# A change to a kernel

A Trainium2 kernel in raw Bass. Each change is traced through the code before it is run; then its result is given, and at the end why.

## The inputs

From the reference program:

~~~python
D_MODEL = 1024
BATCH = 1
SEQ = 512
DEPTH = 1
CHUNK = 64
D_CONV = 1024
CONV_WIDTH = 3
HEAD_DIM = 64
N_HEADS = 16
D_ATT = N_HEADS * HEAD_DIM
Q_BLOCK = 128
N_GROUPS = 4
EXPERTS_PER_GROUP = 8
N_EXPERTS = N_GROUPS * EXPERTS_PER_GROUP
TOP_K = 2
D_EXPERT = 512
MOE_BLOCK = 256
EPS = 1e-6
SPLITS = (D_CONV, D_CONV, D_CONV, D_ATT, D_ATT, D_ATT, N_HEADS, D_MODEL, D_MODEL)
D_IN_PROJ = sum(SPLITS)
DEPTH_2 = 2
RMS_EPS = 1e-6
M_HEADS = 4
M_HEAD_DIM = D_MODEL // 4
M_WIDTH = M_HEADS * M_HEAD_DIM
CONV_K = 4
P_GROUPS = 4
P_WINDOWS = (2, 4, 8, 16)
P_GROUP_DIM = D_MODEL // 4
P_WIDTH = P_GROUPS * P_GROUP_DIM
A_IN = 3 * M_WIDTH + 2 * M_HEADS + 2 * P_WIDTH
A_OUT_IN = M_WIDTH + P_WIDTH
C_HEADS = 8
QK_NOPE = 128
QK_ROPE = 64
QK_HEAD = QK_NOPE + QK_ROPE
V_HEAD = 128
Q_LORA = 384
KV_LORA = 256
C_WIDTH = C_HEADS * V_HEAD
C_IN = Q_LORA + KV_LORA + QK_ROPE + C_WIDTH
ROPE_THETA = 10000.0
N_A = (DEPTH_2 + 1) // 2
N_C = DEPTH_2 // 2
_drawn_inputs = setup_inputs
def setup_inputs(seed=0):
    out = dict(first_inputs(seed))
    for name, value in second_inputs(seed + 1).items():
        if name != "x":
            out[name + "_2"] = value
    return out
def setup_inputs(seed=0):
    import zlib
    import numpy as np
    out = dict(_drawn_inputs(seed))
    spreads = {}
    factors = {'conv_b': 3.604,
     'a_norm_g_2': 2.745,
     'a_conv_b_2': 4.515,
     'a_head_norm_g_2': 7.774,
     'a_skip_2': 8.0,
     'c_norm_g_2': 8.0,
     'c_q_norm_g_2': 8.0,
     'c_kv_norm_g_2': 8.0,
     'c_qn_g_2': 8.0,
     'c_kn_g_2': 8.0}
    for name, (base, spread) in spreads.items():
        noise = np.random.default_rng([zlib.crc32(name.encode()), seed]).standard_normal(out[name].shape)
        drawn = base * np.exp(spread * noise) if base else spread * noise
        out[name] = __import__('jax').numpy.asarray(drawn.astype(out[name].dtype))
    for name, factor in factors.items():
        out[name] = (out[name] * factor).astype(out[name].dtype)
    return out
~~~

## The kernel

This version passes the check below. Parts that the changes do not touch are left out, as marked.

~~~python
from contextlib import ExitStack
import numpy as np
import concourse.bass as bass
from concourse import mybir
F32 = mybir.dt.float32
F32R = mybir.dt.float32r
BF16 = mybir.dt.bfloat16
I32 = mybir.dt.int32
ALU = mybir.AluOpType
ACT = mybir.ActivationFunctionType
AX_X = mybir.AxisListType.X
P = 128
SEQ = 512
D = 1024
TT = SEQ // P
KC = D // P
# ... lines 17 to 25 left out
TOPK = 2
OVF = SEQ * TOPK // CAP - 1
# ... lines 28 to 35 left out
QL, KVL = 384, 256
CIN = (QL + KVL + ROPE) // 2
HALF = ROPE // 2
LAST_KEYS = 10
C_SCALE = QKH ** -0.5
LO = 32
BASE = 16512
# ... lines 43 to 48 stand in the diff
C_ID, C_UP, C_ONE, C_CAUSAL, C_CAUSALT, C_BLOCK, C_IOTA, C_INVF, C_RCNT, C_BACK, C_ROW, C_SPARE, C_END = (
    0, 128, 256, 384, 512, 640, 768, 832, 864, 928, 936, 944, 945)
VECS = ["norm_mix_g", "conv_w0", "conv_w1", "conv_w2", "conv_b", "norm_ffn_g", "a_norm_g", "a_conv_w0",
        "a_conv_w1", "a_conv_w2", "a_conv_w3", "a_conv_b", "a_head_norm_g", "a_skip", "a_pool_scale", "c_norm_g"]
V_QN = len(VECS) * KC
V_KVN = V_QN + QL // P
V_QG = V_KVN + KVL // P
# ... lines 56 to 62 left out
def constants():
# ... lines 64 to 73 left out
    rows = np.arange(TOPK)[:, None] * SEQ + np.arange(TT)[None, :] * P
    c[:, C_ROW:C_SPARE] = rows.reshape(-1)[None, :] + r[:, None] + 1
    c[:, C_SPARE] = TOPK * SEQ + r + 1
# ... lines 77 to 84 left out
def head_steps():
    n, steps, before = H1 * TT, [], ("qk", 0)
    after = {("qk", j): ("qk", j + 1) if j == 6 else ("gatt", j // 2) if j % 2 else ("v1", (j + 1) // 2) for j in range(1, 7)}
    after |= {("v1", s): ("qk", 2 * s + 1) for s in range(4)} | {("gatt", s): ("qk", 2 * s + 2) for s in range(3)}
    after |= {("qk", 6): ("v1", 3), ("v1", 3): ("qk", 7), ("qk", 7): ("gatt", 3), ("gatt", 3): ("att_out", 0)}
    for w in range(KC):
# ... lines 91 to 103 left out
        weight = [1 if key[0] == "v1" else 2 for key, _ in groups]
        place = [(sum(weight[:k + 1]) * len(items) - 1) // sum(weight) for k in range(len(groups))]
        for e, item in enumerate(items):
# ... lines 107 to 109 left out
            for key, _ in here:
# ... lines 111 to 124 left out
def outputs_in_order():
    o = [("hT", 0, j) for j in range(KC)]
# ... lines 127 to 130 left out
    for i, _, done, _, pt, out in head_steps():
# ... lines 132 to 136 left out
    o += [("h2T", 1, TT - 1), ("logits", 0), ("ranks", 0), ("table", 0)]
    o += [("hT", 1, j) for j in range(KC)] + [("xm", j) for j in range(KC)]
# ... lines 139 to 164 left out
def banks_of(order):
    beside = {key for _, _, done, _, _, _ in head_steps() for key in done}
    used, place, turn, dense = [0] * 8, {}, 0, 0
    for key in order:
# ... lines 169 to 186 left out
        elif key[0] == "logits":
# ... lines 188 to 197 left out
def build_kernel(nc, t):
    with ExitStack() as ctx:
# ... lines 200 to 202 left out
            return at(name, list(shape), dt, A0 + i * BIG + extra)
        sems = {}
        def sem(name):
            if name not in sems:
                sems[name] = ctx.enter_context(nc.semaphore(name))
            return sems[name]
# ... lines 209 to 214 stand in the diff
        place = [MISC]
        def misc(name, shape, dt):
            size = int(np.prod(shape[1:])) * (2 if dt == BF16 else 4)
            x = at(name, shape, dt, place[0])
            place[0] += -(-size // 32) * 32
            return x
# ... lines 221 to 238 left out
        tok_w = misc("tok_w", [P, 2, TT], F32)
# ... lines 240 to 250 left out
        def temp(name, i, shape=(P, 512), dt=F32, extra=0):
            return at(name, list(shape), dt, T0 + i * 2048 + extra)
        ident = const[:, C_ID:C_UP]
        def vcol(name, j):
            i = VECS.index(name) * KC + j
            return vec[:, i:i + 1]
        x_tok = big("x_tok", 2, shape=(P, TT, D))
        hT_hi = [big("h1T_hi", 0, F32R), big("h2T_hi", 0, F32R), big("h3T_hi", 4, F32R)]
# ... lines 259 to 269 left out
        x1_tok = big("x1_tok", 6, shape=(P, TT, D))
# ... lines 271 to 290 left out
        junk2 = big("junk2", 5, shape=(P, D))
# ... lines 292 to 295 left out
        g_sb, u_sb = temp("g_sb", 4), temp("u_sb", 5)
        xT = temp("xT", 4, (P, KC, CAP))
        sg, hx = temp("sg", 6, (P, FC, CAP)), temp("hx", 6, (P, FC, CAP), extra=1024)
        hxs = temp("hxs", 7, (P, FC, 2 * CAP), F32R)
        y_low = temp("y_low", 8, (CAP, D))
        hxs_last = temp("hxs_last", 0, (P, FC, 2 * CAP), F32R)
        down_hi_last = big("down_hi_last", 3, F32R, (P, FC, D))
# ... lines 303 to 308 stand in the diff
        les2 = temp("les2", 2, (P, TT, EPG), extra=256)
        cand = temp("cand", 2, (P, TT, EPG), extra=512)
        one1 = temp("one1", 2, (P, TT, EPG), extra=768)
        one2 = temp("one2", 2, (P, TT, EPG), extra=1024)
        one_g = temp("one_g", 2, (P, TT, NG), extra=1280)
        cand_g = temp("cand_g", 2, (P, TT, NG), extra=1408)
        eg = temp("eg", 2, (P, TT, NG), extra=1536)
        wide = temp("wide", 3, (P, TT, NG, EPG))
        hot = temp("hot", 4, (P, TOPK, TT, NG, EPG))
        hots = temp("hots", 5, (P, TT, NG, EPG), BF16)
        novf, incl, first, ones_e = (temp(n, 5, (P, NE), extra=512 + 128 * i) for i, n in enumerate(("novf", "incl", "first", "ones_e")))
        hot_block = temp("hot_block", 6, (P, TOPK * TT, NBLK))
        hot_slot = temp("hot_slot", 7, (P, TOPK * TT, CAP))
# ... lines 322 to 327 left out
        y1_tok, y2_tok = big("y1_tok", 0, shape=(P, TT, D)), big("y2_tok", 1, shape=(P, TT, D))
        x2g_tok = big("x2g_tok", 7, shape=(P, TT, D))
# ... lines 330 to 390 left out
        y_dram = nc.dram_tensor("y_dram", (TOPK * SEQ + CAP, D), F32).ap()
# ... lines 392 to 419 left out
        for _, here, _, _, _, _ in head_steps():
            for key, _ in here:
# ... lines 422 to 432 left out
        slices1 = len(slices)
# ... lines 434 to 462 left out
        def ring_view(ring, n):
            _, parts, cols = slices[n]
            return ring[n % RINGS][:, 0:parts * cols].rearrange("p (c n) -> p c n", c=parts)
# ... lines 466 to 479 left out
        def bank_of(key):
            return bank[place_of[key][0]]
        def open_bank(pe, key):
# ... lines 483 to 485 left out
            return bank[b]
        def until_made(eng, key):
            eng.wait_ge(results, order[key] + 1)
            return bank_of(key)
        def until_taken(eng, key):
            b, n = place_of[key]
            eng.wait_ge(drained[b], n + 1)
        def took(ins, key):
            return ins.then_inc(drained[place_of[key][0]], 1)
        def gains_of(n):
            key = next(k for k, m in slice_no.items() if m == n)
            return [vcol("c_norm_g", 4 * key[2] + c) for c in range(slices[n][1])]
        plan = head_steps()
        in_pieces = {slice_no[key] for _, _, _, now, _, _ in plan for key, _ in now}
        def splits_before(n):
            return sum(PIECES if m in in_pieces else 1 for m in range(n))
        def landings(n):
            return sum(16 * (len(slices[m][0]) if isinstance(slices[m][0], tuple) else 1) for m in range(n % RINGS, n + 1, RINGS))
# ... lines 504 to 506 left out
        w_landed = [sem(f"w_landed{r}") for r in range(RINGS)]
        w_hi_made, w_lo_made = sem("w_hi_made"), sem("w_lo_made")
        loaded = sem("loaded")
# ... lines 510 to 512 left out
        ssq_made, var_made, root_made, normed = sem("ssq_made"), sem("var_made"), sem("root_made"), sem("normed")
# ... lines 514 to 532 left out
        turned_of = lambda x: turned[:, :].rearrange("p (c n) -> p c n", c=KC)[:, :, half_rows(x)]
# ... lines 534 to 543 left out
        moe_first = order[("hT", 1, 0)]
        def moe_drained(b):
            return len([key for key, (at_, _) in place_of.items() if at_ == b and order[key] < moe_first])
        @block.sync
        def _(sp):
            def load_slice(n):
                src, _, _ = slices[n]
                if n >= RINGS and n not in range(slices1, slices1 + RINGS):
# ... lines 552 to 556 left out
                if isinstance(src, tuple):
                    for b, part in enumerate(src):
                        sp.dma_start(ring_view(raw, n)[:, :, b * P:(b + 1) * P], part).then_inc(w_landed[n % RINGS], 16)
                else:
                    sp.dma_start(ring_view(raw, n), src).then_inc(w_landed[n % RINGS], 16)
# ... lines 562 to 579 left out
            for n in range(slices1):
# ... lines 581 to 584 left out
                if n == slice_no[("mix_out", 0, 0)]:
                    until_taken(sp, ("OT1", KC - 1))
                    sp.dma_start(x1_tok[:, :, :], x_v).then_inc(x_back, 16)
# ... lines 588 to 598 left out
            sp.wait_ge(results, order[("logits", 0)] + 1)
# ... lines 600 to 603 left out
            sp.dma_start(gfin[:, :], t["norm_final_g"].unsqueeze(0).to_broadcast([P, D])).then_inc(gfin_loaded, 16)
# ... lines 605 to 618 left out
            load_slice(slices1)
            load_slice(slices1 + 1)
            sp.wait_ge(down_done, NE - 1)
            load_slice(slices1 + 2)
            count, expert_of = over_values(sp)
            with sp.If(count > 0):
                with sp.Fori(0, OVF) as i:
                    with sp.If(count > i):
                        sp.wait_ge(sem("ovf_free"), i + 1)
                        e = expert_of(i)
                        sp.dma_start(ring_gate[0][:, :, :], gate_src(e)).then_inc(sem("ovf_gate"), 16)
                        sp.dma_start(ring_up[0][:, :, :], up_src(e)).then_inc(sem("ovf_up"), 16)
# ... lines 631 to 639 stand in the diff
            first3 = slice_no[("w_out2", 0, 0)]
            for n in range(slices1 + RINGS, n_slices):
                load_slice(n)
                if n == first3:
                    until_taken(sp, ("zp", KC - 1))
                    sp.wait_ge(x3_stored, 16 * TT)
# ... lines 646 to 655 left out
        def _(pool):
            steps = [0]
            def step(ins):
                steps[0] += 1
                ins.then_inc(pool_step, 1)
                pool.wait_ge(pool_step, steps[0])
# ... lines 662 to 670 left out
            for p in range(2):
# ... lines 672 to 674 left out
                pool.dma_start(y_dram[TOPK * SEQ:, :], ys[p][:, :]).then_inc(scattered, 16)
                pool.wait_ge(scattered, 16 * (p + 1))
            pool.wait_ge(h2_stored, 16 * TT)
            pool.wait_ge(results, order[("logits", 0)] + 1)
# ... lines 679 to 682 left out
            def scatter(p):
                pool.indirect_dma_start(out=y_dram, out_offset=bass.IndirectOffsetOnAxis(ap=put_row[p][:, :], axis=0),
                                        in_=ys[p][:, :], in_offset=None,
                                        bounds_check=TOPK * SEQ - 1, oob_is_err=False).then_inc(scattered, 16)
# ... lines 687 to 719 left out
            count, _ = over_values(pool)
# ... lines 721 to 726 left out
            with pool.If(count > 0):
                with pool.Fori(0, OVF) as i:
                    with pool.If(count > i):
# ... lines 730 to 742 left out
                        pool.indirect_dma_start(out=y_dram, out_offset=bass.IndirectOffsetOnAxis(ap=put_row[0][:, :], axis=0),
                                                in_=ys[0][:, :], in_offset=None,
                                                bounds_check=TOPK * SEQ - 1, oob_is_err=False).then_inc(sem("ovf_out"), 16)
# ... lines 746 to 775 left out
        def _(act):
            steps, his, ssqs, roots, vars_ = [0], [0], [0], [0], [0]
            def step(ins):
                steps[0] += 1
                ins.then_inc(act_step, 1)
                act.wait_ge(act_step, steps[0])
            def copy(out, in_, scale=1.0):
                return nc.scalar.activation(out, in_, ACT.Copy, scale=scale)
            def split(n, end):
                if n >= end:
                    return
                act.wait_ge(w_landed[n % RINGS], landings(n))
                if first_gained <= n < end_gained:
                    for c, gain in enumerate(gains_of(n)):
                        ins = copy(ring_view(w_hi, n)[:, c, :], ring_view(raw, n)[:, c, :], gain)
                    ins.then_inc(w_hi_made, 1)
                else:
                    copy(ring_view(w_hi, n), ring_view(raw, n)).then_inc(w_hi_made, 1)
# ... lines 794 to 798 left out
            def evict_hi(key, hi, scale=1.0):
                src = until_made(act, key)
                copy(hi, src[:, :], scale).then_inc(hi_made, 1)
            def squares(src, out, col):
                if ssqs[0]:
                    act.wait_ge(ssq_made, ssqs[0])
                ssqs[0] += 1
                nc.scalar.activation(out, src, ACT.Square, accum_out=ssq[:, col:col + 1]).then_inc(ssq_made, 1)
# ... lines 807 to 810 left out
            nc.scalar.dma_start(const[:, :], t["consts"]).then_inc(loaded, 16)
            nc.scalar.dma_start(vec[:, :], t["vecs"]).then_inc(loaded, 16)
            nc.scalar.dma_start(pos_i[:, :], t["positions"]).then_inc(loaded, 16)
            act.wait_ge(sem("mark_set"), 1)
            step(nc.scalar.activation(mark[:, 3:4], mark[:, 5:6], ACT.Sqrt))
            for tt in range(TT):
                act.wait_ge(x_loaded[tt], 16)
                squares(x_tok[:, tt, :], junk0[:, :], tt)
            def right_scaled(r, dst, src, at_=0):
                act.wait_ge(sem(f"factors_made{r}"), 1)
                for tt in range(TT):
# ... lines 822 to 836 stand in the diff
                for a in range(2):
                    j = 2 * jj + a
                    src = until_made(act, ("cc", j))
                    if j >= 2:
                        act.wait_ge(z_made, j - 1)
                    took(copy(cc_t[j % 2][:, :], src[:, :]), ("cc", j))
                for k in range(3):
                    split(n + 2 + k, slices1)
            for s in range(4):
                for j in (2 * s, 2 * s + 1):
                    src = until_made(act, ("gconv", j))
                    took(nc.scalar.activation(mixT[:, j, :], src[:, :], ACT.Sigmoid), ("gconv", j))
                    if j == 2 * s:
                        split(slice_no[("gconv", s)] + 2, slices1)
            until_made(act, ("forget", 0))
            split(slice_no[("forget", 0)] + 2, slices1)
            for s in range(4):
                until_made(act, ("conv_out", 2 * s + 1))
                split(slice_no[("conv_out", s)] + 2, slices1)
# ... lines 856 to 859 left out
            def split_piece(n, q):
                if q == 0:
                    act.wait_ge(w_landed[n % RINGS], landings(n))
                copy(piece_view(w_hi, n, q), piece_view(raw, n, q)).then_inc(w_hi_made, 1)
# ... lines 864 to 880 left out
            split(slice_no[("v1", 0)] + 2, slices1)
            q1_high(0)
            k1_high(0)
            for i, _, done, now, pt, _ in plan:
                for key, q in now:
                    split_piece(slice_no[key], q)
                if i is not None:
# ... lines 888 to 893 left out
                    took(nc.scalar.activation(p_t[i % 4][:, 0:keys], bank_of(("S1", i))[:, 0:keys], ACT.Exp,
# ... lines 895 to 911 left out
            split(slice_no[("att_out", 1)], slices1)
            def attention(n_items, S, PT, O, p_buf, pT_buf, bias_made, scale, among):
                for step_ in range(n_items + LAG):
# ... lines 915 to 922 left out
                    if 0 <= i < n_items:
# ... lines 924 to 930 left out
                        took(nc.scalar.activation(p_buf[i % 4][:, 0:keys], bank_of((S, i))[:, 0:keys], ACT.Exp,
                                                  bias=b_, scale=s_, accum_out=row_sum[:, i % 8:i % 8 + 1]), (S, i))
            for j in range(KC):
                evict_hi(("OT1", j), o1T_hi[:, j, :])
# ... lines 935 to 937 left out
            for s in range(4):
                until_made(act, ("att_out", 2 * s + 1))
                split(slice_no[("att_out", s)] + 2, slices1)
            def mix_squares(n, tt):
                until_taken(act, ("mix_out", n, tt))
                squares(x1_tok[:, tt, 512 * n:512 * n + 512], sq_junk[:, :], tt * 2 + n)
# ... lines 944 to 946 left out
            split_wide("mix_out", 0, KC, slices1)
# ... lines 948 to 986 left out
            def silu(e):
                act.wait_ge(sums_done, each(e, 1, 1))
                nc.scalar.activation(sg[:, :, :], bank[1][:, 0:FC * CAP].rearrange("p (f c) -> p f c", f=FC), ACT.Silu)\
# ... lines 990 to 993 left out
            def gate_copy(e):
                act.wait_ge(gate_done, each(e, 1, 1))
                copy(g_sb[:, :], bank[2][:, :]).then_inc(gate_out, 1)
            def up_copy(e):
                act.wait_ge(up_done, each(e, 1, 1))
                copy(u_sb[:, :], bank[4][:, :]).then_inc(up_out, 1)
            def y_lows(e):
                act.wait_ge(down_done, each(e, 1, 1))
                copy(y_low[:, 0:512], bank[6][CAP:2 * CAP, :])
                copy(y_low[:, 512:1024], bank[7][CAP:2 * CAP, :]).then_inc(y_low_made, 1)
# ... lines 1004 to 1046 left out
            split(slices1, n_slices)
            act.wait_ge(down_done, NE)
            act.wait_ge(y_made, NE - 1)
            copy(y_low[:, 0:512], bank[3][CAP:2 * CAP, :])
            copy(y_low[:, 512:1024], bank[5][CAP:2 * CAP, :]).then_inc(y_low_made, 1)
            count, _ = over_values(act)
            with act.If(count > 0):
                with act.Fori(0, OVF) as i:
                    with act.If(count > i):
                        act.wait_ge(sem("ovf_gate_made"), i + 1)
                        nc.scalar.activation(sg[:, :, :], bank[2][:, 0:FC * CAP].rearrange("p (f c) -> p f c", f=FC),
                                             ACT.Silu).then_inc(sem("ovf_silu"), 1)
                        act.wait_ge(sem("ovf_y_made"), i + 1)
                        copy(ys[0][:, 0:512], bank[6][0:CAP, :])
# ... lines 1061 to 1070 stand in the diff
            for j in range(KC):
                evict_hi(("hT", 1, j), hT_hi[1][:, j, :], vcol("a_norm_g", j))
            split(slices1 + 1, n_slices)
            act.wait_ge(sem("r_fin_made"), 1)
            for tt in range(TT):
                copy(x1_tok[:, tt, :], x2g_tok[:, tt, :], r_fin[:, tt:tt + 1]).then_inc(sem("x3_made"), 1)
            def conv_silu(j):
# ... lines 1078 to 1082 left out
            for j in range(KC):
                evict_hi(("xm", j), xmT_hi[:, j, :])
# ... lines 1085 to 1135 left out
            for tt in range(TT):
                for h in range(MH):
                    until_taken(act, ("num", h, tt))
                    squares(hm_tok[:, tt, h, :], hsq[:, :], tt * MH + h)
# ... lines 1140 to 1150 left out
            def hm_out(j):
# ... lines 1152 to 1154 left out
                took(copy(hy_t[j % 2][:, :], src[:, :], vcol("a_head_norm_g", j)), ("hmT", j))
# ... lines 1156 to 1189 left out
            def x4_squares(n, tt):
                until_taken(act, ("w_out2", n, tt))
                squares(x4_tok[:, tt, 512 * n:512 * n + 512], sq_junk2[:, :], tt * 2 + n)
            def x4T_high(h, tt):
                src = until_made(act, ("x4T", h, tt))
                copy(hT_hi[2][:, 4 * h:4 * h + 4, tt * P:(tt + 1) * P], src[:, :].rearrange("p (c n) -> p c n", c=4)).then_inc(hi_made, 1)
# ... lines 1196 to 1220 left out
            for tt in range(TT):
                squares(c_tok[:, tt, 0:QL], sq_junk[:, 0:QL], tt)
                squares(c_tok[:, tt, QL:QL + KVL], sq_junk[:, 0:KVL], TT + tt)
                squares(c_tok[:, tt, QL + KVL:], sq_junk[:, 0:ROPE], 2 * TT + tt)
# ... lines 1225 to 1229 left out
            for n in range(2):
# ... lines 1231 to 1235 left out
                if n == 0:
                    for j in range(5):
                        evict_hi(("cT", j), cT_hi[:, j, :], vec[:, V_QN + j:V_QN + j + 1])
            def turned(key, dst, gain=1.0):
                src = until_made(act, key)
                took(copy(dst, src[:, :], gain), key)
            def evict_k(s):
                turned(("knT", s, 0), knT[:, 2 * s, :], vec[:, V_KG:V_KG + 1])
                turned(("knT", s, 1), knT[:, 2 * s + 1, :], vec[:, V_KG:V_KG + 1])
                turned(("kpT", s), kpT[:, s, :])
# ... lines 1246 to 1268 left out
            for s in range(4):
# ... lines 1270 to 1293 left out
                turned(("qnT", s, 0), qnT[:, 2 * s, :], vec[:, V_QG:V_QG + 1])
                turned(("qnT", s, 1), qnT[:, 2 * s + 1, :], vec[:, V_QG:V_QG + 1])
                turned(("qpT", s), qpT[:, s, :])
# ... lines 1297 to 1300 left out
            for j in range(KC):
                evict_hi(("OT3", j), yT3_hi[:, j, :])
# ... lines 1303 to 1305 left out
        def _(pe):
# ... lines 1307 to 1310 left out
            def weights(n):
                pe.wait_ge(w_hi_made, splits_before(n + 1))
                pe.wait_ge(w_lo_made, splits_before(n + 1))
                return ring_view(w_hi, n), ring_view(w_lo, n)
# ... lines 1315 to 1337 left out
            def token_wide(name, n, cols, terms, ready=None, before={}, after=None, tile_ready=None, between={}):
                banks = [bank_of((name, n, tt)) for tt in range(TT)]
# ... lines 1340 to 1364 left out
            def narrow(key, xh, xl):
                w_both, _ = weights(slice_no[key])
# ... lines 1367 to 1369 left out
                    ins = pe.matmul(out[:, :], w_both[:, c, :], xl[:, c, :], start=False, stop=c == KC - 1)
                ins.then_inc(results, 1)
            def transposes(key, pieces):
                out = open_bank(pe, key)
                at_ = 0
                for src, n in pieces:
# ... lines 1376 to 1381 stand in the diff
                        pe.wait_ge(sem(f"left_scaled{r}"), TT)
                    if j == KC // 2:
                        pe.wait_ge(sem(f"right_scaled{r}"), TT)
                    transposes((*key, j), [(src[:, tt, j * P:(j + 1) * P], P) for tt in range(TT)])
            def all_taken(name, n, *rest):
                for j in range(n):
                    until_taken(pe, (name, *rest, j))
            def attention(n_items, S, PT, O, scores, p_buf, pT_buf, v_of, width, ahead):
                for i in range(n_items + LAG + 1):
# ... lines 1391 to 1396 left out
                    if 0 <= k < n_items:
                        out = open_bank(pe, (O, k))
                        until_taken(pe, (PT, k))
                        for b in range(k % TT + 1):
                            ins = pe.matmul(out[:, 0:width], pT_buf[k % 2][:, b, :], v_of(k, b), start=b == 0, stop=b == k % TT)
                        ins.then_inc(results, 1)
# ... lines 1403 to 1408 stand in the diff
                    feature_major(name, jj, lambda j, name=name: (name, j), hT_hi[0], hT_lo[0],
                                  chunk_taken("hT", 0) if name == "cc" else None)
            for s in range(4):
                feature_major("gconv", s, lambda j: ("gconv", j), hT_hi[0], hT_lo[0])
            narrow(("forget", 0), hT_hi[0], hT_lo[0])
            for s in range(4):
                feature_major("conv_out", s, lambda j: ("conv_out", j), yT_hi, yT_lo, chunk_taken("cb"))
            token_major("v1", 0, 256, hT_hi[0], hT_lo[0])
            def dense_group(key, g):
                wh, wl = weights(slice_no[slice_of(key)]) if g == 0 else (ring_view(r, slice_no[slice_of(key)]) for r in (w_hi, w_lo))
                out = open_bank(pe, key) if g == 0 else bank_of(key)
                c = g % KC
                if key[0] == "v1":
                    a = g // KC
                    tk = slice((2 * key[2] + a) * P, (2 * key[2] + a + 1) * P)
                    ins = parts3(out[:, a * 256:(a + 1) * 256], hT_hi[0][:, c, tk], hT_lo[0][:, c, tk], wh[:, c, :], wl[:, c, :],
                                 c == 0, c == KC - 1)
                else:
                    at_ = {"q1": 0, "k1": P, "gatt": key[1] % 2 * P}[key[0]]
                    ins = parts3(out[:, :], wh[:, c, at_:at_ + P], wl[:, c, at_:at_ + P], hT_hi[0][:, c, :], hT_lo[0][:, c, :],
# ... lines 1429 to 1436 left out
            for i, here, _, _, pt, o in plan:
# ... lines 1438 to 1469 left out
            def turn_x1(h, tt):
                until_taken(pe, ("mix_out", h, tt))
                transposes(("h2T", h, tt), [(x1_tok[:, tt, (4 * h + c) * P:(4 * h + c + 1) * P], P) for c in range(4)])
            def logits_of(tt):
                for h in range(2):
                    until_taken(pe, ("h2T", h, tt))
                out = open_bank(pe, ("logits", 0)) if tt == 0 else bank_of(("logits", 0))
# ... lines 1477 to 1501 left out
            for b in range(TT):
                ins = pe.matmul(out[:, TT * NE:(TT + 1) * NE], ones_b[:, :], hots[:, b, :, :].rearrange("p g e -> p (g e)"),
                                start=b == 0, stop=b == TT - 1)
            ins.then_inc(results, 1)
            pe.wait_ge(sem("slots_made"), 1)
            out = open_bank(pe, ("table", 0))
# ... lines 1508 to 1513 stand in the diff
                rows = xg[:, :].rearrange("t (p c) -> t c p", c=KC)
                return pe.transpose(turned[:, c * P:(c + 1) * P], rows[:, c, :], ident)
            def turn_rows(done):
                rows = xg[0:CAP, :].rearrange("t (p c) -> t c p", c=KC)
                for c in range(KC):
                    ins = pe.transpose(bank[0][:, c * CAP:(c + 1) * CAP], rows[:, c, :], ident[0:CAP, 0:CAP])
# ... lines 1520 to 1526 left out
            def down_product(w, x, done):
                for a in range(2):
                    for f in range(FC):
                        ins = pe.matmul(bank[6 + a][0:CAP, :], x[:, f, :], w[:, f, a * 512:(a + 1) * 512],
# ... lines 1531 to 1546 left out
            def gate_product(e, p):
                gate_waits(e, p)
                both_halves(bank[2], xs[p], gate_hi, gate_lo[p], ring_gate[p], e, gate_lo_made, gate_done)
# ... lines 1550 to 1553 left out
            def sum_of(k):
                src, f = (g_sb, u_sb)[k // FC], k % FC
                return pe.matmul(bank[1][:, k * CAP:(k + 1) * CAP], src[:, f * P:(f + 1) * P], twice[:, :], start=True, stop=True)
# ... lines 1557 to 1566 left out
            def gate_among(e, p, turn_next):
                gate_waits(e, p)
                for c in range(KC):
                    ins = row_product(bank[2], xs[p], gate_hi, gate_lo[p], ring_gate[p], c, e, gate_lo_made)
# ... lines 1571 to 1586 left out
            def down_both(e, p):
                pe.wait_ge(hx_lo_made, each(e, 1, 1))
                pe.wait_ge(y_made, each(e, 1))
                for f in range(FC):
                    if f % (FC // 2) == 0:
                        pe.wait_ge(down_lo_made, each(e, 2, 1 + f // (FC // 2)))
                    for w in (down_hi, down_lo[p]):
                        for a in range(2):
                            ins = pe.matmul(bank[6 + a][:, :], hxs[:, f, :], w[:, f, a * 512:(a + 1) * 512],
                                            start=f == 0 and w is down_hi, stop=f == FC - 1 and w is not down_hi)
                ins.then_inc(down_done, 1)
            def up_both(e, p):
                both_halves(bank[4], xs[p], up_hi, up_lo[p], ring_up[p], e, up_lo_made, up_done)
# ... lines 1600 to 1619 left out
            for f in range(FC):
                if f % (FC // 2) == 0:
                    pe.wait_ge(down_lo_made, 2 * (NE - 1) + 1 + f // (FC // 2))
                for w in (down_hi_last, down_lo_last):
                    for a in range(2):
                        ins = pe.matmul(bank[(3, 5)[a]][:, :], hxs_last[:, f, :], w[:, f, a * 512:(a + 1) * 512],
                                        start=f == 0 and w is down_hi_last, stop=f == FC - 1 and w is not down_hi_last)
            ins.then_inc(down_done, 1)
            count, _ = over_values(pe)
            with pe.If(count > 0):
                with pe.Fori(0, OVF) as i:
                    with pe.If(count > i):
# ... lines 1632 to 1634 left out
                        pe.wait_ge(sem("ovf_xt"), i + 1)
                        pe.wait_ge(sem("ovf_gate"), i * 16 + 16)
                        up_product(bank[2], ring_gate[0], xT, sem("ovf_gate_made"))
                        pe.wait_ge(sem("ovf_up"), i * 16 + 16)
                        up_product(bank[4], ring_up[0], xT, sem("ovf_up_made"))
                        pe.wait_ge(sem("ovf_hx"), i + 1)
# ... lines 1641 to 1646 stand in the diff
            narrow(("gates", 0), hT_hi[1], hT_lo[1])
            for n in range(2):
                token_wide("om", n, 512, [(hT_hi[1], hT_lo[1], 0), (hT_hi[1], hT_lo[1], 4)])
            all_taken("xm", KC)
            wh, wl = weights(slice_no[("v2", 0)])
            for h in range(MH):
# ... lines 1653 to 1673 left out
            for k, src in enumerate((g_i, g_e)):
                for tt in range(TT):
                    ins = pe.transpose(out[:, (k * TT + tt) * MH:(k * TT + tt + 1) * MH], src[:, tt * P:(tt + 1) * P],
                                       ident[0:MH, 0:MH])
# ... lines 1678 to 1707 left out
            for s in range(4):
# ... lines 1709 to 1712 left out
                feature_major("zm", s, lambda j: ("zm", j), hT_hi[1], hT_lo[1])
            for s in range(4):
                feature_major("xp", s, lambda j: ("xp", j), hT_hi[1], hT_lo[1])
            for s in range(4):
                feature_major("zp", s, lambda j: ("zp", j), hT_hi[1], hT_lo[1])
# ... lines 1718 to 1739 left out
            h3_terms = [(hT_hi[2], hT_lo[2], 0), (hT_hi[2], hT_lo[2], 4)]
# ... lines 1741 to 1804 left out
        def _(dve):
            steps, his, ssqs, norms = [0], [0], [0], [0]
            V = nc.vector
            def step(ins):
                steps[0] += 1
                ins.then_inc(dve_step, 1)
                dve.wait_ge(dve_step, steps[0])
            def split(n, end):
                if n >= end:
                    return
                dve.wait_ge(w_landed[n % RINGS], landings(n))
                dve.wait_ge(w_hi_made, splits_before(n + 1))
                if n in narrow_slices:
                    V.tensor_tensor(ring_view(w_hi, n)[:, :, P // 2:], ring_view(raw, n)[:, :, 0:P // 2],
                                    ring_view(w_hi, n)[:, :, 0:P // 2].bitcast(F32), ALU.subtract).then_inc(w_lo_made, 1)
                elif first_gained <= n < end_gained:
                    for c, gain in enumerate(gains_of(n)):
                        ins = V.scalar_tensor_tensor(out=ring_view(w_lo, n)[:, c, :], in0=ring_view(raw, n)[:, c, :], scalar=gain,
                                                     in1=ring_view(w_hi, n)[:, c, :].bitcast(F32), op0=ALU.mult, op1=ALU.subtract)
                    ins.then_inc(w_lo_made, 1)
                else:
                    V.tensor_tensor(ring_view(w_lo, n), ring_view(raw, n), ring_view(w_hi, n).bitcast(F32), ALU.subtract)\
                        .then_inc(w_lo_made, 1)
            def split_piece(n, q):
                dve.wait_ge(w_hi_made, splits_before(n) + q + 1)
                V.tensor_tensor(piece_view(w_lo, n, q), piece_view(raw, n, q), piece_view(w_hi, n, q).bitcast(F32), ALU.subtract)\
# ... lines 1831 to 1842 left out
            def rsqrt(n, width, waits, src=ssq, halved=False):
                ssqs[0] += waits
                if waits:
                    dve.wait_ge(ssq_made, ssqs[0])
# ... lines 1847 to 1869 left out
                    V.tensor_scalar(dst[:, tt, 0:D // 2], src[:, tt, 0:D // 2], rstd[:, at_ + tt:at_ + tt + 1], None, ALU.mult)\
                        .then_inc(sem(f"left_scaled{r}"), 1)
            def split_sum(val, hi, lo):
                step(V.tensor_copy(hi, val))
                return V.tensor_tensor(lo, val, hi.bitcast(F32), ALU.subtract)
            V.memset(mark[:, 5:6], 1.0).then_inc(sem("mark_set"), 1)
# ... lines 1876 to 1881 stand in the diff
            split(1, slices1)
            for jj in range(4):
                n = slice_no[("cc", jj)]
                split(n + 2, slices1)
                for j in (2 * jj, 2 * jj + 1):
                    z, acc = z_t[j % 2], acc_t[j % 2]
# ... lines 1888 to 1891 left out
                    step(V.tensor_scalar(acc[:, :], z[:, :], vcol("conv_w2", j), vcol("conv_b", j), ALU.mult, ALU.add))
                    step(V.scalar_tensor_tensor(out=acc[:, 1:], in0=z[:, 0:SEQ - 1], scalar=vcol("conv_w1", j), in1=acc[:, 1:],
                                                op0=ALU.mult, op1=ALU.add))
                    took(V.scalar_tensor_tensor(out=acc[:, 2:], in0=z[:, 0:SEQ - 2], scalar=vcol("conv_w0", j), in1=acc[:, 2:],
                                                op0=ALU.mult, op1=ALU.add), ("cu", j))
                    until_taken(dve, ("cu", j))
                split(n + 3, slices1)
# ... lines 1899 to 1903 left out
                split(n + 4, slices1)
            for s in range(4):
                until_made(dve, ("gconv", 2 * s))
                split(slice_no[("gconv", s)] + 2, slices1)
            def log_gate(src, low, x, ab, logs, one, bias, made, log_made):
                step(V.tensor_copy(x[:, :], low))
                step(V.scalar_tensor_tensor(out=x[:, :], in0=src, scalar=bias, in1=x[:, :], op0=ALU.add, op1=ALU.add))
                V.scalar_tensor_tensor(out=ab[:, :], in0=x[:, :], scalar=-1.0, in1=x[:, :], op0=ALU.mult, op1=ALU.max)\
                    .then_inc(made, 1)
# ... lines 1913 to 1920 left out
            split(slice_no[("forget", 0)] + 2, slices1)
            step(V.memset(neg[:, :].bitcast(F32), 0.0))
            step(V.memset(f_one[:, :], 1.0))
            step(V.tensor_tensor(var[:, :], ident[:, 0:H1], ident[:, LO:LO + H1], ALU.add))
            step(V.tensor_tensor(root[:, :], ident[:, 2 * LO:2 * LO + H1], ident[:, 3 * LO:3 * LO + H1], ALU.add))
            step(V.tensor_tensor(pick_r[:, :], var[:, :], root[:, :], ALU.add))
            for s in range(4):
# ... lines 1928 to 1935 left out
                split(slice_no[("conv_out", s)] + 2, slices1)
# ... lines 1937 to 1957 left out
            split(slice_no[("v1", 0)] + 2, slices1)
            q1_low(0)
            k1_low(0)
            for i, _, done, now, pt, o in plan:
# ... lines 1962 to 1986 left out
            split(slice_no[("att_out", 1)], slices1)
# ... lines 1988 to 2011 left out
            for s in range(4):
# ... lines 2013 to 2019 left out
                split(slice_no[("att_out", s)] + 2, slices1)
            dve.wait_ge(x_back, 16)
            def mix_add(n, tt):
                src = until_made(dve, ("mix_out", n, tt))
                xv = x1_tok[:, tt, 512 * n:512 * n + 512]
                took(V.tensor_tensor(xv, src[:, :], xv, ALU.add), ("mix_out", n, tt))
            def gained(n, tt):
                until_taken(dve, ("mix_out", n, tt))
                V.tensor_tensor(h2g[:, tt, 512 * n:512 * n + 512], x1_tok[:, tt, 512 * n:512 * n + 512],
                                g_ffn[:, 512 * n:512 * n + 512], ALU.mult).then_inc(sem("h2_gained"), 1)
            split_wide("mix_out", 0, KC, slices1)
# ... lines 2031 to 2048 left out
            src = until_made(dve, ("logits", 0))
            took(V.tensor_tensor(lg[:, :, :], src[:, 0:TT * 36].rearrange("p (t n) -> p t n", t=TT),
                                 rstd[:, 0:TT].unsqueeze(2).to_broadcast([P, TT, 36]), ALU.mult), ("logits", 0))
            until_taken(dve, ("logits", 0))
# ... lines 2053 to 2057 left out
            on_q = lambda a, n: a.unsqueeze(2).to_broadcast([P, TOPK * TT, n])
            over_q = lambda a, n: a.unsqueeze(1).to_broadcast([P, TOPK * TT, n])
# ... lines 2060 to 2088 left out
            wide2 = hot_slot[:, :, 0:NE].rearrange("p (k t) e -> p k t e", k=TOPK)
            V.tensor_scalar(counts[:, 8:], src[:, TT * NE:(TT + 1) * NE], -1.0, None, ALU.add)
            step(V.tensor_tensor(wide2, of_expert, src[:, 0:TT * NE].rearrange("p (t e) -> p t e", t=TT).unsqueeze(1)
                                 .to_broadcast([P, TOPK, TT, NE]), ALU.mult))
# ... lines 2093 to 2100 left out
            step(V.tensor_tensor(wide2, of_expert, first[:, :].unsqueeze(1).unsqueeze(1).to_broadcast([P, TOPK, TT, NE]), ALU.mult))
# ... lines 2102 to 2144 left out
            def gated(e):
                dve.wait_ge(silu_made, each(e, 1, 1))
                V.tensor_tensor(hx[:, :, :], sg[:, :, :], bank[1][:, FC * CAP:].rearrange("p (f c) -> p f c", f=FC), ALU.mult)\
# ... lines 2148 to 2151 left out
            def y_sum(e, p):
                dve.wait_ge(y_low_made, each(e, 1, 1))
                dve.wait_ge(scattered, each(e, 16, 16))
                for a in range(2):
                    ins = V.tensor_tensor(ys[p][:, a * 512:(a + 1) * 512], bank[6 + a][0:CAP, :], y_low[:, a * 512:(a + 1) * 512], ALU.add)
# ... lines 2157 to 2166 left out
            dve.wait_ge(results, order[("logits", 0)] + 1)
            V.tensor_tensor(twice[:, :], ident[:, 0:CAP], ident[:, CAP:2 * CAP], ALU.add).then_inc(sem("routed"), 1)
# ... lines 2169 to 2177 left out
            step(V.tensor_tensor(tok_w[:, 0, :], den, g_val, ALU.mult))
            step(V.tensor_tensor(tok_w[:, 1, :], tok_w[:, 0, :], e2, ALU.mult))
# ... lines 2180 to 2201 left out
            for a in range(2):
                ins = V.tensor_tensor(ys[1][:, a * 512:(a + 1) * 512], bank[(3, 5)[a]][0:CAP, :], y_low[:, a * 512:(a + 1) * 512], ALU.add)
            ins.then_inc(y_made, 1)
            count, _ = over_values(dve)
            with dve.If(count > 0):
                with dve.Fori(0, OVF) as i:
                    with dve.If(count > i):
                        dve.wait_ge(sem("ovf_turned"), i + 1)
                        V.tensor_copy(xT[:, :, :], bank[0][:, :].rearrange("p (c n) -> p c n", c=KC)).then_inc(sem("ovf_xt"), 1)
                        dve.wait_ge(sem("ovf_silu"), i + 1)
# ... lines 2212 to 2228 stand in the diff
            step(V.tensor_scalar(var[:, 0:TT], ssq[:, 0:TT], 1.0 / D, EPS, ALU.mult, ALU.add))
            step(V.tensor_scalar(ssum[:, 0:TT], ssq[:, TT:2 * TT], 1.0 / D, None, ALU.mult))
            norms[0] += 1
            V.scalar_tensor_tensor(out=var[:, TT:2 * TT], in0=var[:, 0:TT], scalar=EPS, in1=ssum[:, 0:TT],
                                   op0=ALU.mult, op1=ALU.add).then_inc(var_made, 1)
            newton_steps(2 * TT)
            left_scaled(1, x2n_tok, x2g_tok, TT)
            V.tensor_copy(r_fin[:, :], rstd[:, 0:TT]).then_inc(sem("r_fin_made"), 1)
            V.memset(mark[:, 2:3], 0.0).then_inc(sem("r_fin_made"), 1)
            for j in range(KC):
                evict_lo(("hT", 1, j), hT_hi[1][:, j, :], hT_lo[1][:, j, :], vcol("a_norm_g", j))
            split(slices1 + 1, n_slices)
            for s in range(4):
                for j in (2 * s, 2 * s + 1):
# ... lines 2243 to 2249 left out
                    step(V.tensor_scalar(cv[:, :], src[:, :], vcol("a_conv_w3", j), vcol("a_conv_b", j), ALU.mult, ALU.add))
                    for back in (1, 2, 3):
                        ins = V.scalar_tensor_tensor(out=cv[:, back:], in0=src[:, 0:SEQ - back], scalar=vcol(f"a_conv_w{3 - back}", j),
# ... lines 2253 to 2334 left out
            def ya(j):
# ... lines 2336 to 2339 left out
                step(V.scalar_tensor_tensor(out=hy[:, :], in0=hx_t[j % 2][:, :], scalar=vcol("a_skip", j), in1=hy[:, :],
# ... lines 2341 to 2387 left out
            for j in range(KC):
# ... lines 2389 to 2395 left out
                took(V.scalar_tensor_tensor(out=yb[:, :], in0=src[:, :], scalar=vcol("a_pool_scale", j), in1=zpT[:, j, :],
# ... lines 2397 to 2406 left out
            def x4T_low(h, tt):
# ... lines 2408 to 2411 left out
                took(V.tensor_tensor(hT_lo[2][:, 4 * h:4 * h + 4, at_], src[:, :].rearrange("p (c n) -> p c n", c=4),
                                     hT_hi[2][:, 4 * h:4 * h + 4, at_].bitcast(F32), ALU.subtract), ("x4T", h, tt))
# ... lines 2414 to 2552 left out
def kernel(**inputs):
# ... lines 2554 to 2558 left out
    vec_of = {
        "norm_mix_g": a["norm_mix_g"], "conv_b": a["conv_b"], "norm_ffn_g": a["norm_ffn_g"], "a_norm_g": a["a_norm_g_2"][0],
# ... lines 2561 to 2597 left out
~~~

## The check

Each version is built for the chip and then run in the instruction-level simulator with its race detector on. The run must end, and the outputs must be finite and agree with the reference within bounds. A version can fail by a data race, a semaphore race, a deadlock, NaN or inf, wrong values, a read of memory that it has not written, or a refusal by the build. The simulator fills memory that was never written with NaN and refuses most reads of bytes that still belong to an earlier tile. The race detector takes semaphore waits and drains, with what follows from them, as order. Queue order serves between TensorE's matmuls and transposes, except in the row-tile case below; on another engine it does not order a compute instruction's write after an earlier compute instruction's read, whatever the distance. It also counts as data races, when nothing orders them, two engines on one PSUM bank and 32-partition quadrant, reads included; two matmuls from different row tiles of one tiling mode into one bank and quadrant; and two Pool instructions in which different Q7 cores both read or both write the same 16 partitions, the cores being counted from each operand's start partition. A wait on an engine's compute instruction covers its earlier compute instructions. Most reads of SBUF or PSUM bytes last written under another tensor's name are refused, padding included.

## Change 1, to the kernel above

~~~diff
--- before.py
+++ after.py
@@ -43,6 +43,7 @@
 SLICE = 8192
 RINGS = 3
 BIG = 16384
+TILES2, TILE_ON_PE = (0, 2, 1, 3), 1
 A0 = BASE + 2 * RINGS * SLICE
 V2_PAD = 128
 MISC = A0 + 8 * BIG + V2_PAD
@@ -209,6 +210,7 @@
         turned = ctx.enter_context(nc.psum_tensor("turned", [P, 1024], F32))
         bank = [turned[:, 512 * (i // 3):512 * (i // 3) + 512] if i in (0, 3)
                 else ctx.enter_context(nc.psum_tensor(f"bank{i}", [P, 512], F32)) for i in range(8)]
+        x2_psum = turned
         raw = [at(f"w_raw{r}", [P, SLICE // 4], F32, BASE + r * SLICE) for r in range(RINGS)]
         w_lo = [at(f"w_lo{r}", [P, SLICE // 4], F32R, BASE + r * SLICE) for r in range(RINGS)]
         w_hi = [at(f"w_hi{r}", [P, SLICE // 4], F32R, BASE + (RINGS + r) * SLICE) for r in range(RINGS)]
@@ -303,6 +305,7 @@
         down_last = big("down_last", 4, shape=(P, FC, D))
         down_lo_last = big("down_lo_last", 4, F32R, (P, FC, D))
         gfin = temp("gfin", 10, (P, D))
+        w_diag = temp("w_diag", 1, (P, TOPK, P))
         w_router = temp("w_router", 0, (P, KC, 36))
         lg = temp("lg", 1, (P, TT, 36))
         les = temp("les", 2, (P, TT, EPG))
@@ -631,9 +634,9 @@
                         sp.dma_start(ring_down[0][:, :, :], down_src(e)).then_inc(sem("ovf_down"), 16)
             sp.wait_ge(moe_done, 1)
             y_v = y_dram[0:TOPK * SEQ, :].rearrange("(k t p) d -> k p t d", k=TOPK, p=P)
-            for tt in range(TT):
-                sp.dma_start(y1_tok[:, tt, :], y_v[0, :, tt, :]).then_inc(sem(f"y_loaded{tt}"), 16)
-                sp.dma_start(y2_tok[:, tt, :], y_v[1, :, tt, :]).then_inc(sem(f"y_loaded{tt}"), 16)
+            for tt in TILES2:
+                sp.dma_start(y1_tok[:, tt, :], y_v[0, :, tt, :]).then_inc(sem(f"y1_loaded{tt}"), 16)
+                sp.dma_start(y2_tok[:, tt, :], y_v[1, :, tt, :]).then_inc(sem(f"y2_loaded{tt}"), 16)
             for tt in range(TT):
                 sp.wait_ge(sem("x3_made"), tt + 1)
                 sp.dma_start(x3_dram[tt * P:(tt + 1) * P, :], x1_tok[:, tt, :]).then_inc(x3_stored, 16)
@@ -822,15 +825,16 @@
                     copy(dst[:, tt, D // 2:], src[:, tt, D // 2:], rstd[:, at_ + tt:at_ + tt + 1]).then_inc(sem(f"right_scaled{r}"), 1)
             take_root(TT)
             right_scaled(0, x_tok, x_tok)
-            split(0, slices1)
+            act.wait_ge(w_landed[0], landings(0))
+            copy(ring_view(w_hi, 0)[:, 0:KC // 2, :], ring_view(raw, 0)[:, 0:KC // 2, :]).then_inc(w_hi_made, 1)
             act.wait_ge(loaded, 48)
+            for j in range(KC):
+                evict_hi(("hT", 0, j), hT_hi[0][:, j, :], vcol("norm_mix_g", j))
             copy(id_b[:, :], ident).then_inc(const_made, 1)
             copy(causal_b[:, :], const[:, C_CAUSAL:C_CAUSALT]).then_inc(const_made, 1)
             copy(block_b[:, :], const[:, C_BLOCK:C_IOTA]).then_inc(const_made, 1)
             copy(up_b[:, :], const[:, C_UP:C_ONE]).then_inc(const_made, 1)
             copy(ones_b[:, :], const[:, C_ONE:C_CAUSAL]).then_inc(const_made, 1)
-            for j in range(KC):
-                evict_hi(("hT", 0, j), hT_hi[0][:, j, :], vcol("norm_mix_g", j))
             split(1, slices1)
             for jj in range(4):
                 n = slice_no[("cc", jj)]
@@ -1061,10 +1065,16 @@
                         copy(ys[0][:, 512:1024], bank[7][0:CAP, :]).then_inc(sem("ovf_ys"), 1)
             step(nc.scalar.activation(mark[:, 3:4], const[:, C_ONE:C_ONE + 1], ACT.Sqrt))
             act.wait_ge(moe_done, 1)
-            for tt in range(TT):
-                act.wait_ge(sem("x2_made"), 2 * tt + 1)
-                squares(x1_tok[:, tt, :], junk2[:, :], tt)
-                act.wait_ge(sem("x2_made"), 2 * tt + 2)
+            made = 0
+            for tt in TILES2:
+                made += 1
+                act.wait_ge(sem("x2_made"), made)
+                if tt == TILE_ON_PE:
+                    squares(x2_psum[:, :], junk2[:, :], tt)
+                else:
+                    squares(x1_tok[:, tt, :], junk2[:, :], tt)
+                    made += 1
+                    act.wait_ge(sem("x2_made"), made)
                 squares(x2g_tok[:, tt, :], junk2[:, :], TT + tt)
             take_root(2 * TT)
             right_scaled(1, x2n_tok, x2g_tok, TT)
@@ -1376,6 +1386,9 @@
                     ins = pe.transpose(out[0:src.shape[-1], at_:at_ + n], src, ident)
                     at_ += n
                 ins.then_inc(results, 1)
+            def idle_turns(out, n):
+                for _ in range(n):
+                    pe.transpose(out[:, 0:P], ident, ident)
             def scaled_turn(r, key, src):
                 for j in range(KC):
                     if j == 0:
@@ -1403,6 +1416,9 @@
                     if i < n_items:
                         scores(i, open_bank(pe, (S, i))).then_inc(results, 1)
             pe.wait_ge(loaded, 48)
+            pe.wait_ge(loaded, 48)
+            pe.wait_ge(ssq_made, 2)
+            idle_turns(bank[7], 27)
             scaled_turn(0, ("hT", 0), x_tok)
             for jj in range(4):
                 for name in ("cc", "cu", "cb"):
@@ -1508,6 +1524,8 @@
             for q in range(TOPK * TT):
                 ins = pe.matmul(out[0:CAP, 0:NBLK], hot_slot[:, q, :], hot_block[:, q, :], start=q == 0, stop=q == TOPK * TT - 1)
             ins.then_inc(results, 1)
+            until_taken(pe, ("logits", 0))
+            idle_turns(bank_of(("logits", 0)), 26)
             for b in range(8):
                 pe.wait_ge(drained[b], moe_drained(b))
             def turn_pair(c):
@@ -1641,6 +1659,19 @@
                         pe.wait_ge(sem("ovf_down"), i * 16 + 16)
                         down_product(ring_down[0], hx, sem("ovf_y_made"))
             pe.wait_ge(moe_done, 1)
+            idle_turns(bank[6], 22)
+            for a in range(2):
+                pe.matmul(bank[3 * a][:, :], ident, x1_tok[:, TILE_ON_PE, a * 512:(a + 1) * 512], start=True, stop=False)
+            pe.wait_ge(sem("w_diag_made"), TOPK)
+            pe.wait_ge(sem(f"y1_loaded{TILE_ON_PE}"), 16)
+            for a in range(2):
+                pe.matmul(bank[3 * a][:, :], w_diag[:, 0, :], y1_tok[:, TILE_ON_PE, a * 512:(a + 1) * 512], start=False, stop=False)
+            pe.wait_ge(sem(f"y2_loaded{TILE_ON_PE}"), 16)
+            for a in range(2):
+                ins = pe.matmul(bank[3 * a][:, :], w_diag[:, 1, :], y2_tok[:, TILE_ON_PE, a * 512:(a + 1) * 512], start=False, stop=True)
+            ins.then_inc(sem("x2_summed"), 1)
+            pe.wait_ge(sem("x2_made"), 2 * TT - 2)
+            idle_turns(bank[6], 24)
             scaled_turn(1, ("hT", 1), x2n_tok)
             for s in range(4):
                 feature_major("xm", s, lambda j: ("xm", j), hT_hi[1], hT_lo[1], chunk_taken("hT", 1))
@@ -1876,6 +1907,8 @@
             rsqrt(TT, D, TT)
             left_scaled(0, x_tok, x_tok)
             dve.wait_ge(loaded, 48)
+            dve.wait_ge(w_landed[0], landings(0))
+            step(V.tensor_copy(ring_view(w_hi, 0)[:, KC // 2:, :], ring_view(raw, 0)[:, KC // 2:, :]))
             split(0, slices1)
             for j in range(KC):
                 evict_lo(("hT", 0, j), hT_hi[0][:, j, :], hT_lo[0][:, j, :], vcol("norm_mix_g", j))
@@ -2212,17 +2245,29 @@
                         dve.wait_ge(sem("ovf_up_made"), i + 1)
                         V.tensor_tensor(hx[:, :, :], sg[:, :, :], bank[4][:, 0:FC * CAP].rearrange("p (f c) -> p f c", f=FC), ALU.mult)\
                             .then_inc(sem("ovf_hx"), 1)
+            for q in range(TOPK):
+                V.tensor_scalar(w_diag[:, q, :], ident, tok_w[:, q, TILE_ON_PE:TILE_ON_PE + 1], None, ALU.mult)\
+                    .then_inc(sem("w_diag_made"), 1)
             dve.wait_ge(moe_done, 1)
             split(slices1, n_slices)
-            for tt in range(TT):
-                dve.wait_ge(sem(f"y_loaded{tt}"), 32)
+            made = 0
+            for tt in TILES2:
+                if tt == TILE_ON_PE:
+                    dve.wait_ge(sem("x2_summed"), 1)
+                    made += 1
+                    V.tensor_tensor(x2g_tok[:, tt, :], x2_psum[:, :], gfin[:, :], ALU.mult).then_inc(sem("x2_made"), 1)
+                    continue
+                dve.wait_ge(sem(f"y1_loaded{tt}"), 16)
                 step(V.scalar_tensor_tensor(out=x1_tok[:, tt, :], in0=y1_tok[:, tt, :], scalar=tok_w[:, 0, tt:tt + 1],
                                             in1=x1_tok[:, tt, :], op0=ALU.mult, op1=ALU.add))
+                dve.wait_ge(sem(f"y2_loaded{tt}"), 16)
+                made += 1
                 V.scalar_tensor_tensor(out=x1_tok[:, tt, :], in0=y2_tok[:, tt, :], scalar=tok_w[:, 1, tt:tt + 1],
                                        in1=x1_tok[:, tt, :], op0=ALU.mult, op1=ALU.add).then_inc(sem("x2_made"), 1)
-                if tt == 0:
+                if made == 1:
                     dve.wait_ge(gfin_loaded, 16)
-                dve.wait_ge(sem("x2_made"), 2 * tt + 1)
+                dve.wait_ge(sem("x2_made"), made)
+                made += 1
                 V.tensor_tensor(x2g_tok[:, tt, :], x1_tok[:, tt, :], gfin[:, :], ALU.mult).then_inc(sem("x2_made"), 1)
             ssqs[0] += 2 * TT
             dve.wait_ge(ssq_made, ssqs[0])
~~~

### Trace

1. Hunks in order.
 - Constants `TILES2 = (0, 2, 1, 3)`, `TILE_ON_PE = 1`.
 - `x2_psum = turned`: the [P, 1024] PSUM tensor holding `bank[0]` and `bank[3]`.
 - `w_diag`: temp 1, [128, 2, 128] fp32, 1024 bytes.
 - SP: loads in TILES2 order, `y_loaded{tt}` becomes `y1_loaded{tt}` and `y2_loaded{tt}`.
 - ACT start: only half of slice 0 is copied into `w_hi`; the constant copies move behind the hT evictions.
 - ACT second norm: tile 1 is squared out of `x2_psum`; `made` counts.
 - PE: `idle_turns` into bank 7, the logits bank and bank 6; tile 1 summed by six matmuls into banks 0 and 3.
 - DVE: the second half of slice 0; `w_diag`; the tile loop.

2. Slice 0. ACT writes `ring_view(w_hi, 0)[:, 0:KC // 2, :]` and raises `w_hi_made` once. DVE waits `w_landed[0]`, writes chunks 4 to 7 inside `step`, which waits for completion, then `split(0)` waits `w_hi_made` >= `splits_before(1)` = 1. Could PE read the DVE half too early? `weights` also waits `w_lo_made` >= 1, raised by the DVE subtraction, which comes after the stepped copy. Could that subtraction overwrite `raw` (same address as `w_lo`) while ACT reads it? The `w_hi_made` wait covers ACT's read. Both halves are rounded into F32R by a copy, and `split_sum` already uses `V.tensor_copy` for that. One increment each, so later counts hold.

3. Constant copies after the evictions. Does an hT eviction depend on `const_made`? `evict_hi` waits `results`; the PE transposes use `ident`, guarded by `loaded` 48. `evict_lo` is on DVE with no constant in its printed lines. The printed consumers of the cast constants, such as `ones_b`, come later. Lines 1307-1310 are left out and nothing is claimed of them. No cycle shows.

4. First idle turns: `ssq_made` >= 2 comes from ACT squares that wait only on `x_loaded` and earlier squares, so it arrives. `ident` is loaded (3 DMAs, 48). Bank 7 has no earlier reader; later writers are PE itself, where queue order serves. The transposes are 128 by 128, one row tile, and fp32 output matches the input.

5. Idle turns into the logits bank, after the table's last matmul. DVE took the logits, and `until_taken(pe, ("logits", 0))` waits for that. Is the table or the ranks in the same bank? The placement in lines 169-197 is left out; `banks_of` has an arm of its own for logits, and the line does not show the others. The table is still unread here, so a shared bank would spoil it. It cannot be decided from print; nothing printed puts them together. Nothing counted is altered, because `idle_turns` increments nothing, and the drained waits follow.

6. Does `moe_done` cover bank 6, 0 and 3 readers? In the normal path the last expert's DVE sum reads banks 3 and 5 and raises `y_made`; ACT's `y_low` copies precede it through `y_low_made`. SP loads `y_dram` directly behind `moe_done`, so that semaphore has to follow the last scatter, which needs `ys[1]`. Bank 6 was last read by the previous `y_sum`, earlier on DVE. In the overflow loop ACT reads bank 6 and 7 into `ys[0]` before Pool scatters it; DVE reads bank 0 into `xT` before that chain. The idle turns therefore find bank 6 free.

7. Sum on PE. `ident` as lhsT, `x1_tok[:, 1, 0:512]` as rhs: ident.T @ x1 = x1, [128, 512] fp32, one bank each: `bank[0]`, `bank[3]`. `start=True` opens a group in each; the two banks are different zero regions, so neither clears the other. Then diag(w0) @ y1 with start=False, diag(w1) @ y2 with stop. Values are x1 + w0*y1 + w1*y2, as the replaced code gave. fp32 matmul with plain F32 operands is already used in `sum_of`. Zeros times finite rows stay zero; all rows of y were consumed before too.

8. `w_diag`. DVE writes q = 0 and 1, each raising `w_diag_made`; PE waits 2. `tok_w` was stepped long before. Temp 1 holds `lg` (576 bytes), read in routing and finished. Temp 0's `hxs_last` is 4*128*4 = 2048 bytes and ends exactly at temp 1. `w_router` is 1152 bytes. Temps 2 and above start past 4096. Other temp declarations in lines 271-295 and 322-327 are left out. On the printed ones no overlap is live. The DVE write precedes `moe_done`, but DVE has by then waited the last `down_done` chain through `y_low_made`.

9. Counter trace. DVE: tile 0 sum gives 1, wait 1, gain 2; tile 2: 3, wait 3, 4; tile 1: wait `x2_summed`, gain 5; tile 3: 6, wait 6, 7. ACT: tile 0 waits 1 then 2; tile 2 waits 3 then 4; tile 1 waits 5; tile 3 waits 6 then 7. These agree. ACT still makes 8 squares, matching `ssqs[0] += 2 * TT`.

10. Do ACT and DVE both read banks 0 and 3 at once? DVE's `V.tensor_tensor(x2g_tok[:, tt, :], x2_psum[:, :], gfin[:, :], ALU.mult)` itself raises the 5th count on completion, and ACT's `squares(x2_psum...)` waits 5. So the reads are serial. Each has a single PSUM input across two adjacent banks; the Trainium skill's advanced details allow one instruction to read several PSUM banks. `gfin_loaded` was awaited at made == 1 on tile 0.

11. Does PE overwrite banks 0 and 3 before ACT's squares finish? PE waits `x2_made` 6, which does not cover ACT, but the idle turns then go to bank 6. `scaled_turn(1, ...)` waits `left_scaled1` before the first transpose; `left_scaled` follows DVE's wait for all 8 squares. That closes it.

12. Cycle? DVE tile 1 needs `x2_summed`; PE needs `moe_done`, `w_diag_made` (raised before DVE's own wait) and the y1/y2 loads for tile 1, which SP issues third unconditionally. PE's wait for 6 needs DVE's tile 3, after `x2_summed`. It runs out.

13. `x1_tok` tile 1 now keeps its old value. Its later use is ACT's `copy(x1_tok[:, tt, :], x2g_tok[:, tt, :], ...)`, which overwrites it from `x2g_tok`; `r_fin_made` follows PE's read through `x2_summed` and DVE. The squares use the PSUM sum, so no stale value is squared. `h2T_hi` shares big 0 with `y1_tok`, but its eviction follows PE's transposes, hence PE's read.

14. Weighing: no printed line gives a fault. The unseen points are the logits bank's neighbours and other residents of temp 1. The riskiest new access is ACT reading `x2_psum` beside DVE, closed by `act.wait_ge(sem("x2_made"), made)` with made = 5. Forecast: the version passes.

Verdict before the run: it passes the check (chance of passing: 80 in 100).

### Result

The version passed the check. It also gave the right result on a Trainium2 chip.

## Why change 1 passed

A near version failed with a data race:

~~~text
PsumBankConflict: PSUM bank conflict (core 0): Activation READ(turned) and the earlier DVE READ(turned) both use PSUM bank 0, partitions 0-31, and nothing orders them: the earlier instruction is DVE instruction #938 and engine Activation is only synchronized with DVE instructions through #937.
Prior Instruction I-12500 : DVE TensorTensor wait:S[x2_summed]>=1 out=[dt.float32@x2g_tok_206_set+1024:[[4096, 128], [1, 1024]]] in=[dt.float32@turned_set:[[1024, 128], [1, 1024]], dt.float32@gfin_175_set:[[1024, 128], [1, 1024]]] op=AluOpType.mult  update:S[x2_made]++1
[cut]
~~~

From that version to this one:

~~~diff
--- before.py
+++ after.py
@@ -1068,13 +1068,12 @@
             made = 0
             for tt in TILES2:
+                made += 1
+                act.wait_ge(sem("x2_made"), made)
                 if tt == TILE_ON_PE:
-                    act.wait_ge(sem("x2_summed"), 1)
                     squares(x2_psum[:, :], junk2[:, :], tt)
                 else:
+                    squares(x1_tok[:, tt, :], junk2[:, :], tt)
                     made += 1
                     act.wait_ge(sem("x2_made"), made)
-                    squares(x1_tok[:, tt, :], junk2[:, :], tt)
-                made += 1
-                act.wait_ge(sem("x2_made"), made)
                 squares(x2g_tok[:, tt, :], junk2[:, :], TT + tt)
             take_root(2 * TT)
~~~

The likeliest break is tile 1's two PSUM reads. DVE runs `V.tensor_tensor(x2g_tok[:, tt, :], x2_psum[:, :], gfin[:, :], ALU.mult)` and ACT runs `squares(x2_psum[:, :], junk2[:, :], tt)`. Both read `turned`, that is banks 0 and 3, on all partitions, once PE has raised `x2_summed`.

The line that keeps them apart is ACT's `act.wait_ge(sem("x2_made"), made)` ahead of the branch. After tiles 0 and 2, `made` is 4, so tile 1 waits for 5, which DVE raises with that same multiply.

The near version waited only `act.wait_ge(sem("x2_summed"), 1)` before the squares and took the `x2_made` wait afterwards. That orders ACT after PE's matmuls but not against DVE's read. The message names the two reads: Activation READ(turned) against DVE instruction #938, the TensorTensor that waits `x2_summed` and updates `x2_made`, with ACT synchronized only through #937.

The deciding rule is that two engines may not use one PSUM bank and quadrant at once, reads included. The check, the message and the Trainium skill's PSUM page all state it; that page reports wrong data and an error for such reads on trn2. The near version on a chip: not run.

PE's next writes to those banks wait `left_scaled1`, behind all 8 squares.

The trace in hindsight. Step 10 decided it, on step 9's counts: DVE raises 7, ACT waits 1, 2, 3, 4, 5, 6, 7, PE waits 6, and ACT makes 8 squares. All recount correctly.

Step 4 is false in "wait only on `x_loaded` and earlier squares": ACT's queue first passes `act.wait_ge(sem("mark_set"), 1)`, which DVE's opening memset raises. Its conclusion stands.

Step 5 left open whether the logits bank holds the ranks or the table; lines 169-197 are left out, and the pass settles that the idle turns spoil nothing checked. Step 8's doubt about unseen residents of temp 1 is settled the same way. Its "start past 4096" is off for temp 2, which starts at `T0 + 2 * 2048`, that is at 4096; `w_diag` ends at 3072, so the conclusion stands. Step 6 inferred what `moe_done` covers from its use by SP, since its increment is not printed. Step 3 claimed nothing of the left-out lines 1307-1310; the pass settles that no deadlock lies there.

To carry over. When a change lets two engines read a sum directly from PSUM, check that the second reader waits on the first reader's completion, because a wait on the producing matmul leaves the two reads unordered in the same bank and quadrant.
